# Reordering of the step schedule: early weight splits, softmax finishing steps and top-k rounds

A Trainium2 kernel in raw Bass, reviewed for correctness before it was run.

## The reference

~~~python
import math
import jax, jax.numpy as jnp
from jax import lax
import numpy as np
D_MODEL = 1024
BATCH = 1
SEQ = 512
DEPTH = 1
CHUNK = 64
Q_BLOCK = 128
EPS = 1e-6
H_A = 4
DH_A = 64
W_A = H_A * 2 * DH_A
H_B = 8
DH_B = 64
W_B = H_B * DH_B
H_I = 4
D_I = 64
TOPK_MAX = 256
N_MEM = 256
H_X = 4
DH_X = D_MODEL // H_X
N_GROUPS = 4
EXP_PER_GROUP = 8
N_EXPERTS = N_GROUPS * EXP_PER_GROUP
TOP_K_INNER = 2
D_EXPERT = 512
MOE_BLOCK = 256
IN_WIDTHS = (H_A * 2 * DH_A, H_A * 2 * DH_A, H_A * 2 * DH_A, H_B * DH_B, DH_B, DH_B, H_I * D_I, D_I, H_I)
D_IN = sum(IN_WIDTHS)
IN_SPLITS = tuple(sum(IN_WIDTHS[:i + 1]) for i in range(len(IN_WIDTHS) - 1))
kernel_name = "hybrid_diff_dsa_hiermoe_block"
def rms_norm(x, g):
    xf = x.astype(jnp.float32)
    y = xf * lax.rsqrt(jnp.mean(xf * xf, axis=-1, keepdims=True) + EPS)
    return (y * g.astype(jnp.float32)).astype(x.dtype)
def alibi_slopes(n):
    return jnp.asarray([2.0 ** (-8.0 * (i + 1) / n) for i in range(n)], dtype=jnp.float32)
def to_blocks(a):
    b, s = a.shape[:2]
    a = a.reshape((b, s // Q_BLOCK, Q_BLOCK) + a.shape[2:])
    return jnp.moveaxis(a, 1, 0)
def from_blocks(o):
    o = jnp.moveaxis(o, 0, 1)
    return o.reshape((o.shape[0], o.shape[1] * o.shape[2]) + o.shape[3:])
def chunk_allowed(t, s):
    return (t[:, None] // CHUNK) >= (s[None, :] // CHUNK)
def diff_attention(q, k, v, lam, slopes):
    s_len = q.shape[1]
    pos = jnp.arange(s_len, dtype=jnp.int32)
    scale = DH_A ** -0.5
    def one_block(args):
        q_blk, t = args
        sc = jnp.einsum('bqhmd,bshmd->bhmqs', q_blk, k).astype(jnp.float32) * scale
        dist = jnp.abs(t[:, None] - pos[None, :]).astype(jnp.float32)
        sc = sc - slopes[None, :, None, None, None] * dist
        sc = jnp.where(chunk_allowed(t, pos), sc, -jnp.inf)
        p = jax.nn.softmax(sc, axis=-1)
        a = p[:, :, 0] - lam * p[:, :, 1]
        return jnp.einsum('bhqs,bshe->bqhe', a.astype(v.dtype), v)
    o = lax.map(one_block, (to_blocks(q), pos.reshape(-1, Q_BLOCK)))
    return from_blocks(o)
def dsa_attention(q, k, v, q_idx, k_idx, w_idx, slopes, k_sel):
    s_len = q.shape[1]
    pos = jnp.arange(s_len, dtype=jnp.int32)
    scale = DH_B ** -0.5
    gather = jax.vmap(lambda arr, ii: arr[ii])
    def one_block(args):
        q_blk, qi_blk, wi_blk, t = args
        dots = jnp.einsum('bqhd,bsd->bqhs', qi_blk, k_idx).astype(jnp.float32)
        isc = jnp.einsum('bqhs,bqh->bqs', jax.nn.relu(dots), wi_blk.astype(jnp.float32))
        isc = jnp.where(chunk_allowed(t, pos)[None], isc, -jnp.inf)
        top_val, top_idx = lax.top_k(isc, k_sel)
        valid = top_val > -jnp.inf
        k_g = gather(k, top_idx)
        v_g = gather(v, top_idx)
        sc = jnp.einsum('bqhd,bqkd->bhqk', q_blk, k_g).astype(jnp.float32) * scale
        dist = jnp.abs(t[None, :, None] - top_idx).astype(jnp.float32)
        sc = sc - slopes[None, :, None, None] * dist[:, None]
        sc = jnp.where(valid[:, None], sc, -jnp.inf)
        p = jax.nn.softmax(sc, axis=-1)
        return jnp.einsum('bhqk,bqkd->bqhd', p.astype(v.dtype), v_g)
    o = lax.map(one_block, (to_blocks(q), to_blocks(q_idx), to_blocks(w_idx), pos.reshape(-1, Q_BLOCK)))
    return from_blocks(o)
def memory_cross_attention(xn, memn, w_cq, w_ckv, w_co):
    b, s, d = xn.shape
    m = memn.shape[1]
    q = (xn @ w_cq).reshape(b, s, H_X, DH_X)
    k, v = jnp.split((memn @ w_ckv).reshape(m and b, m, 2, H_X, DH_X), 2, axis=2)
    k, v = k[:, :, 0], v[:, :, 0]
    sc = jnp.einsum('bshd,bmhd->bhsm', q, k).astype(jnp.float32) * (DH_X ** -0.5)
    p = jax.nn.softmax(sc, axis=-1)
    o = jnp.einsum('bhsm,bmhd->bshd', p.astype(v.dtype), v).reshape(b, s, d)
    return o @ w_co
def hier_moe(x2, w_group, b_group, w_router, b_router, w1, w3, w2):
    n, d = x2.shape
    g_logits = (x2 @ w_group).astype(jnp.float32) + b_group.astype(jnp.float32)
    p_group = jax.nn.softmax(g_logits, axis=-1)
    g_idx = jnp.argmax(g_logits, axis=-1).astype(jnp.int32)
    p_g = jnp.take_along_axis(p_group, g_idx[:, None], axis=1)[:, 0]
    e_logits = ((x2 @ w_router).astype(jnp.float32) + b_router.astype(jnp.float32)).reshape(n, N_GROUPS, EXP_PER_GROUP)
    e_in = jnp.take_along_axis(e_logits, g_idx[:, None, None], axis=1)[:, 0]
    top_p, top_i = lax.top_k(jax.nn.softmax(e_in, axis=-1), TOP_K_INNER)
    gate = p_g[:, None] * top_p / jnp.sum(top_p, axis=-1, keepdims=True)
    expert = g_idx[:, None] * EXP_PER_GROUP + top_i.astype(jnp.int32)
    flat_e = expert.reshape(-1)
    n_assign = flat_e.shape[0]
    flat_tok = jnp.repeat(jnp.arange(n, dtype=jnp.int32), TOP_K_INNER)
    flat_gate = gate.reshape(-1)
    order = jnp.argsort(flat_e)
    sorted_e = flat_e[order]
    counts = jnp.bincount(flat_e, length=N_EXPERTS).astype(jnp.int32)
    padded = (counts + MOE_BLOCK - 1) // MOE_BLOCK * MOE_BLOCK
    pad_end = jnp.cumsum(padded)
    pad_start = pad_end - padded
    start = jnp.cumsum(counts) - counts
    rank = jnp.arange(n_assign, dtype=jnp.int32) - start[sorted_e]
    dest = pad_start[sorted_e] + rank
    n_blocks = -(-n_assign // MOE_BLOCK) + N_EXPERTS
    n_slots = n_blocks * MOE_BLOCK
    slot_tok = jnp.full((n_slots,), n, dtype=jnp.int32).at[dest].set(flat_tok[order])
    slot_gate = jnp.zeros((n_slots,), jnp.float32).at[dest].set(flat_gate[order])
    block_expert = jnp.minimum(
        jnp.searchsorted(pad_end, jnp.arange(n_blocks, dtype=jnp.int32) * MOE_BLOCK, side='right'),
        N_EXPERTS - 1).astype(jnp.int32)
    x_pad = jnp.concatenate([x2, jnp.zeros((1, d), x2.dtype)], axis=0)
    def expert_block(args):
        tok, gte, e = args
        xb = x_pad[tok]
        hb = jax.nn.silu(xb @ w1[e]) * (xb @ w3[e])
        return (hb @ w2[e]) * gte[:, None].astype(x2.dtype)
    y_slots = lax.map(expert_block, (slot_tok.reshape(n_blocks, MOE_BLOCK),
                                     slot_gate.reshape(n_blocks, MOE_BLOCK), block_expert))
    y = jnp.zeros((n + 1, d), x2.dtype).at[slot_tok].add(y_slots.reshape(n_slots, d))
    return y[:n]
def setup_inputs(seed: int = 0) -> dict:
    key = jax.random.key(seed)
    ks = jax.random.split(key, 32)
    def nrm(k, shape, scale):
        return jax.random.normal(k, shape, jnp.float32) * scale
    def gain(k, shape):
        return 1.0 + 0.02 * jax.random.normal(k, shape, jnp.float32)
    L, D = DEPTH, D_MODEL
    return {
        "x": nrm(ks[0], (BATCH, SEQ, D), 1.0),
        "mem": nrm(ks[1], (BATCH, N_MEM, D), 1.0),
        "mix_norm": gain(ks[2], (L, D)),
        "w_in": nrm(ks[3], (L, D, D_IN), D ** -0.5),
        "lam_q1": nrm(ks[4], (L, DH_A), 0.1),
        "lam_k1": nrm(ks[5], (L, DH_A), 0.1),
        "lam_q2": nrm(ks[6], (L, DH_A), 0.1),
        "lam_k2": nrm(ks[7], (L, DH_A), 0.1),
        "diff_subln": gain(ks[8], (L, 2 * DH_A)),
        "w_branch_a": nrm(ks[9], (L, W_A, D), W_A ** -0.5),
        "w_branch_b": nrm(ks[10], (L, W_B, D), W_B ** -0.5),
        "w_gate": nrm(ks[11], (L, D, 2 * D), D ** -0.5),
        "b_gate": nrm(ks[12], (L, 2 * D), 0.02),
        "w_out": nrm(ks[13], (L, D, D), D ** -0.5),
        "cross_norm": gain(ks[14], (L, D)),
        "mem_norm": gain(ks[15], (L, D)),
        "w_cq": nrm(ks[16], (L, D, D), D ** -0.5),
        "w_ckv": nrm(ks[17], (L, D, 2 * D), D ** -0.5),
        "w_co": nrm(ks[18], (L, D, D), D ** -0.5),
        "ffn_norm": gain(ks[19], (L, D)),
        "w_group": nrm(ks[20], (L, D, N_GROUPS), D ** -0.5),
        "b_group": nrm(ks[21], (L, N_GROUPS), 0.01),
        "w_router": nrm(ks[22], (L, D, N_EXPERTS), D ** -0.5),
        "b_router": nrm(ks[23], (L, N_EXPERTS), 0.01),
        "w1": nrm(ks[24], (L, N_EXPERTS, D, D_EXPERT), D ** -0.5),
        "w3": nrm(ks[25], (L, N_EXPERTS, D, D_EXPERT), D ** -0.5),
        "w2": nrm(ks[26], (L, N_EXPERTS, D_EXPERT, D), D_EXPERT ** -0.5),
        "final_norm": gain(ks[27], (D,)),
    }
def reference(x, mem, mix_norm, w_in, lam_q1, lam_k1, lam_q2, lam_k2, diff_subln, w_branch_a, w_branch_b,
              w_gate, b_gate, w_out, cross_norm, mem_norm, w_cq, w_ckv, w_co, ffn_norm, w_group, b_group,
              w_router, b_router, w1, w3, w2, final_norm):
    b, s, d = x.shape
    k_sel = min(TOPK_MAX, s // 4)
    slopes_a = alibi_slopes(H_A)
    slopes_b = alibi_slopes(H_B)
    h = x
    for l in range(DEPTH):
        lambda_init = 0.8 - 0.6 * math.exp(-0.3 * l)
        xn = rms_norm(h, mix_norm[l])
        q_a, k_a, v_a, q_b, k_b, v_b, q_i, k_i, w_i = jnp.split(xn @ w_in[l], IN_SPLITS, axis=-1)
        lam = (jnp.exp(jnp.sum(lam_q1[l].astype(jnp.float32) * lam_k1[l].astype(jnp.float32)))
               - jnp.exp(jnp.sum(lam_q2[l].astype(jnp.float32) * lam_k2[l].astype(jnp.float32)))
               + lambda_init)
        y_a = diff_attention(q_a.reshape(b, s, H_A, 2, DH_A), k_a.reshape(b, s, H_A, 2, DH_A),
                             v_a.reshape(b, s, H_A, 2 * DH_A), lam, slopes_a)
        y_a = (rms_norm(y_a, diff_subln[l]) * (1.0 - lambda_init)).reshape(b, s, W_A)
        y_b = dsa_attention(q_b.reshape(b, s, H_B, DH_B), k_b, v_b,
                            q_i.reshape(b, s, H_I, D_I), k_i,
                            w_i * (H_I ** -0.5 * D_I ** -0.5), slopes_b, k_sel).reshape(b, s, W_B)
        gates = jax.nn.sigmoid((xn @ w_gate[l]).astype(jnp.float32) + b_gate[l].astype(jnp.float32)).astype(h.dtype)
        g_a, g_b = jnp.split(gates, 2, axis=-1)
        merged = g_a * (y_a @ w_branch_a[l]) + g_b * (y_b @ w_branch_b[l])
        h = h + merged @ w_out[l]
        h = h + memory_cross_attention(rms_norm(h, cross_norm[l]), rms_norm(mem, mem_norm[l]),
                                       w_cq[l], w_ckv[l], w_co[l])
        y_f = hier_moe(rms_norm(h, ffn_norm[l]).reshape(b * s, d), w_group[l], b_group[l],
                       w_router[l], b_router[l], w1[l], w3[l], w2[l])
        h = h + y_f.reshape(b, s, d)
    return rms_norm(h, final_norm)
_drawn_inputs = setup_inputs
def setup_inputs(seed=0):
    import zlib
    import numpy as np
    out = dict(_drawn_inputs(seed))
    spreads = {}
    factors = {'lam_q2': 2.759,
     'b_gate': 4.429,
     'cross_norm': 6.169,
     'mem_norm': 8.0,
     'b_group': 56.736,
     'b_router': 33.808,
     'final_norm': 9.706,
     'ffn_norm': 8.0}
    for name, (base, spread) in spreads.items():
        noise = np.random.default_rng([zlib.crc32(name.encode()), seed]).standard_normal(out[name].shape)
        drawn = base * np.exp(spread * noise) if base else spread * noise
        out[name] = __import__('jax').numpy.asarray(drawn.astype(out[name].dtype))
    for name, factor in factors.items():
        out[name] = (out[name] * factor).astype(out[name].dtype)
    return out
~~~

## The kernel before

This version passed the check below.

Parts that the change does not touch are left out, as marked.

~~~python
import math
import concourse.bass as bass
from concourse import mybir
EPS = 1e-6
D = 1024
SEQ = 512
P = 128
KT = D // P
TT = SEQ // P
CHUNK = 64
H_A, DH_A = 4, 64
H_B, DH_B = 8, 64
H_I, D_I = 4, 64
K_SEL = min(256, SEQ // 4)
N_MEM = 256
MT = N_MEM // P
H_X = 4
DH_X = D // H_X
NG, EPG = 4, 8
NE = NG * EPG
DE = 512
BLK = 64
TOPK = 2
MAX_OVER = SEQ * TOPK // (BLK + 1) + 1
N_BLOCKS = -(-(NE + MAX_OVER + 1) // 2) * 2
NQ = N_BLOCKS // 2
NOQ = NQ - NE // 2
NONE_AT = 2048
LAMBDA_INIT = 0.8 - 0.6 * math.exp(-0.3 * 0)
BIG = 1e30
TAKEN = -3e38
NROUND = K_SEL // 8
C_QA, C_KA, C_VA = 0, 512, 1024
C_QB, C_KB, C_VB = 1536, 2048, 2112
C_QI, C_KI, C_WI = 2176, 2432, 2496
def build(nc, x, mem, mix_norm, w_in, lam_q1, lam_k1, lam_q2, lam_k2, diff_subln, w_branch_a, w_branch_b,
# ... lines 37 to 39 left out
    ACT, ALU, AX = mybir.ActivationFunctionType, mybir.AluOpType, mybir.AxisListType
# ... lines 41 to 47 left out
    KB = 1024
    R_RAW = region(48 * KB)
    R_W = region(32 * KB)
    R_A = region(32 * KB)
    R_B = region(32 * KB)
    R_C = region(41 * KB)
    R_H = region(16 * KB)
    R_S = region(8 * KB - 1200)
    WORK1, DIST, ZERO = R_S, R_S + KB, R_S + 3 * KB
    small_at = [4 * KB]
    WCH = 2048
# ... lines 59 to 61 left out
    E_SLOTS = [R_A, R_RAW + 32 * KB, R_B, R_RAW, R_RAW + 16 * KB, R_W, R_W + 16 * KB, R_B + 16 * KB, R_A + 16 * KB]
    NS = len(E_SLOTS)
# ... lines 64 to 98 left out
    RT = 1988
# ... lines 100 to 108 left out
    XT = [at(f"XT{b}", [P, KT, P], f32, R_C, (24, 8)[b] * KB) for b in (0, 1)]
    sg = at("sg", [P, DE], f32, R_C, 20 * KB)
    Hs = at("Hs", [P, DE], f32, R_C, 22 * KB)
    HT = at("HT", [P, 4, P], f32, R_C, 28 * KB)
# ... lines 113 to 115 left out
    S = at("S", [P, SEQ], f32r, R_C, 39 * KB)
# ... lines 117 to 153 left out
            n *= s
        t = at(name, shape, dtype, R_S, small_at[0])
        small_at[0] += -(-n // 32) * 32
        assert small_at[0] <= 8 * KB - 1200, small_at
        return t
    work = [None, at("work1", [P, 256], f32, WORK1), at("work2", [P, 384], f32, R_RAW, 44 * KB),
            at("work3", [P, 512], f32, R_RAW, 46 * KB)]
    dist = at("dist", [P, SEQ], f32, DIST)
    ident = small("ident", [P, P])
    cols = small("cols", [P, 49])
    wi = small("wi", [P, TT, H_I])
    ones_f = at("ones_f", [P, P], f32, ZERO)
    neglam = small("neglam", [P, 4])
    ss = small("ss", [P, 16])
    rs = small("rs", [P, 16])
    nw = small("nw", [P, 16])
    vv = small("vv", [P, 16])
    sqr = small("sqr", [P, 16])
    nmax = small("nmax", [P, 3, 4])
    ssum = small("ssum", [P, 3, 4])
    rsum = small("rsum", [P, 3, 4])
    top8 = small("top8", [P, 8])
    g12 = small("g12", [P, TOPK, TT])
    slot_f = small("slot_f", [P, TOPK * TT])
    twice = small("twice", [P, TOPK * TT])
    x_at = small("x_at", [P, NE // 2], i32)
    lane_col = small("lane_col", [P, 1])
    pair_slots = small("pair_slots", [P, NE // 2])
    pair_gates = small("pair_gates", [P, NE // 2])
    gate_part = [small(f"gate_part{i}", [P, TOPK * TT], bf16) for i in range(3)]
    gate_rest = small("gate_rest", [P, TOPK * TT])
    lane = small("lane", [P, P])
    lane2 = at("lane2", [P, P], f32, ZERO, 512)
    odd_e = small("odd_e", [P, NE])
    gain_x = small("gain_x", [P, KT])
    pairs = small("pairs", [P, NQ])
    p_col = small("p_col", [P, 1])
    tile_col = small("tile_col", [P, TOPK * TT])
    blocks_o = small("blocks_o", [P, 2 * NOQ])
    over_i = small("over_i", [P, 1 + MAX_OVER], i32)
    crows = at("crows", [49, P], f32, R_RAW, 32 * KB)
    lamr = at("lamr", [P, 4, DH_A], f32, R_RAW, 34 * KB)
    lamp = at("lamp", [P, 2, DH_A], f32, R_RAW, 36 * KB)
    rt_at = [0]
    def rview(*shape):
        n = 1
        for s in shape:
            n *= s
        v = rt[:, rt_at[0]:rt_at[0] + n]
        rt_at[0] += n
        assert rt_at[0] <= RT
        return v if len(shape) == 1 else v.rearrange("p (a b) -> p a b", b=shape[1])
    rview(64)
    r_iota, r_iotam = rview(NE), rview(NE)
    r_log, r_el, r_tmp = rview(TT, NG + NE), rview(TT, NE), rview(TT, NE)
    r_oh2 = rview(TOPK * TT, NE)
    r_oh = [r_oh2[:, 0:TT, :], r_oh2[:, TT:, :]]
    r_gmax, r_m1, r_m2, r_least, r_gsum, r_e2, r_d2 = (rview(TT) for _ in range(7))
    r_goh, r_gdif, r_gexp = rview(TT, NG), rview(TT, NG), rview(TT, NG)
    r_rank = rview(TT + 1, NE)
    r_over, r_one, r_end, r_base, r_first, r_rest = (rview(NE) for _ in range(6))
    r_full = rview(SEQ // BLK - 1, NE)
    r_cmp = rview(MAX_OVER, NE)
    r_list = rview(1 + MAX_OVER)
    xrows = nc.dram_tensor("xrows", (SEQ, D), f32).ap()
    ps = [nc.alloc_psum_tensor(f"ps{b}", [P, 512], f32) for b in range(8)]
    win = w_in[0].rearrange("(k p) n -> p k n", p=P)
    wg = w_gate[0].rearrange("(k p) n -> p k n", p=P)
    wa = w_branch_a[0].rearrange("(k p) n -> p k n", p=P)
    wb = w_branch_b[0].rearrange("(k p) n -> p k n", p=P)
    wo = w_out[0].rearrange("(k p) n -> p k n", p=P)
    wcq = w_cq[0].rearrange("(k p) n -> p k n", p=P)
    wckv = w_ckv[0].rearrange("(k p) n -> p k n", p=P)
    wco = w_co[0].rearrange("(k p) n -> p k n", p=P)
    chunks = []
    def fm_chunk(src, c0):
        chunks.append((256, [(src[:, :, c0:c0 + 256], 0, KT, 0, 256)]))
        return len(chunks) - 1
    def tm_chunks(src, c0):
        for half in (0, 1):
            chunks.append((512, [(src[:, 4 * half:4 * half + 4, c0:c0 + 512], 0, 4, 0, 512)]))
        return len(chunks) - 2
    chunks.append((128, [(win[:, :, c:c + 64], 0, KT, o, 64) for o, c in ((0, C_KB), (64, C_KI))]))
    CH_K = 0
    chunks.append((68, [(win[:, :, C_VB:C_VB + 64], 0, KT, 0, 64), (win[:, :, C_WI:C_WI + 4], 0, KT, 64, 4)]))
    CH_VBWI = 1
    CH_QI = fm_chunk(win, C_QI)
    CH_QA = [fm_chunk(win, C_QA + 256 * j) for j in (0, 1)]
    CH_KA = [fm_chunk(win, C_KA + 256 * j) for j in (0, 1)]
    CH_VA = tm_chunks(win, C_VA)
    CH_QB = [fm_chunk(win, C_QB + 256 * j) for j in (0, 1)]
    CH_G = [fm_chunk(wg, 256 * j) for j in range(8)]
    CH_BR = []
    for j in range(4):
        chunks.append((256, [(wa[:, :, 256 * j:256 * j + 256], 0, 4, 0, 256),
                             (wb[:, :, 256 * j:256 * j + 256], 4, 8, 0, 256)]))
        CH_BR.append(len(chunks) - 1)
    CH_WO = [tm_chunks(wo, 512 * n) for n in (0, 1)]
    CH_CK = [fm_chunk(wckv, 256 * j) for j in range(4)]
    CH_CV = [tm_chunks(wckv, D + 512 * n) for n in (0, 1)]
    CH_CQ = [fm_chunk(wcq, 256 * j) for j in range(4)]
    CH_CO = [tm_chunks(wco, 512 * n) for n in (0, 1)]
    NCH = len(chunks)
    RING = 3
    raw_dmas = [0] * RING
    raw_need = []
    for n, (_, parts) in enumerate(chunks):
        raw_dmas[n % RING] += len(parts)
        raw_need.append(16 * raw_dmas[n % RING])
    def chunk_cols(n):
        ncol, parts = chunks[n]
        return ncol * max(k1 for _, _, k1, _, _ in parts)
    A_UNITS = [("A", qt, hd) for qt in range(TT) for hd in range(H_A)]
    B_UNITS = [("B", qt, pair) for qt in range(TT) for pair in range(H_B // 2)]
    UNITS = A_UNITS + B_UNITS
    steps = [("norm", "x"), ("cols",), ("split", 0)]
    steps += [("xT", k) for k in range(KT)] + [("split", 1)]
    def fm(n, js=(0, 1)):
        for j in js:
            steps.append(("fm", n, j))
        if n + 2 < NCH:
            steps.append(("split", n + 2))
    def tm(n, kind, between=()):
        steps.append(("tm", n, kind, 0))
        steps.append(("split", n + 2))
        steps.extend(between)
        steps.append(("tm", n, kind, 1))
        steps.extend([("tmout", n, kind)])
        if n + 3 < NCH:
            steps.append(("split", n + 3))
    fm(CH_K, (0,))
    steps.append(("vbwi",))
    steps.append(("split", CH_VBWI + 2))
    steps += [("fm", CH_QI, 0), ("vbwiT",), ("fm", CH_QI, 1), ("split", CH_QI + 2), ("lambda",)]
    selecting = [("index", qt, hd) for qt in range(1, TT) for hd in range(H_I)]
    selecting += [("topk", qt, r) for qt in range(1, TT) for r in range(NROUND)]
    def select(n=2):
        steps.extend(selecting[:n])
        del selecting[:n]
    for n in CH_QA + CH_KA:
        for j in (0, 1):
            steps.append(("fm", n, j))
            if j == 1:
                steps.append(("split", n + 2))
            select(4 if selecting[0][:2] != ("topk", 2) else 3)
    steps.append(("tm", CH_VA, "va", 0))
    select(5)
    steps += [("split", CH_VA + 2), ("score", 0), ("score", 1), ("tm", CH_VA, "va", 1)]
    select(5)
    steps += [("tmout", CH_VA, "va"), ("split", CH_VA + 3)]
    steps += [("exp", 0), ("exp", 1), ("score", 2)]
    for n in CH_QB:
        steps.append(("fm", n, 0))
        if n == CH_QB[1]:
            steps.append(("fin", 0))
        select(2)
        steps.append(("fm", n, 1))
        steps.append(("split", n + 2))
        select(2)
    gate_tiles = [(CH_G[g // 2], g % 2) for g in range(2 * KT)]
    for u in range(len(UNITS)):
        steps.append(("tr", u))
        if u + 1 < len(UNITS):
            steps.append(("fin", u + 1))
        if u + 3 < len(UNITS):
            _, qt, _ = UNITS[u + 3]
            assert not any(q <= qt for _, q, _ in selecting) or UNITS[u + 3][0] == "A"
            steps.append(("score", u + 3))
        if u + 2 < len(UNITS):
            steps.append(("exp", u + 2))
        if u % 4 == 0 and u:
            steps.append(("split", CH_G[u // 4 - 1] + 2))
        if u < 2 * len(gate_tiles):
            n, j = gate_tiles[u // 2]
            steps.append(("fm" if u % 2 else "fm_half", n, j))
        steps.append(("av", u))
        if u < 2 * TT or u >= len(A_UNITS):
            select(1)
        if u == len(UNITS) - 2:
            steps.append(("yanorm",))
    n = CH_BR[0]
    steps += [("sigmoid", 0), ("merge_b", n, 0)] + [("yT", "a", j) for j in range(4)] + [("merge_b", n, 1)]
    steps += [("split", CH_G[-1] + 2)] + [("sigmoid", i) for i in range(1, KT // 2)]
    for n in CH_BR:
        for j in (0, 1):
            steps += [("merge_b", n, j)] if n > CH_BR[0] else []
            steps += [("merge_a", n, j), ("merge", n, j)]
        steps.append(("split", n + 2))
    steps.append(("norm", "mem"))
    tm(CH_WO[0], "wo0")
    n = CH_WO[1]
    steps += [("tm", n, "wo1", 0), ("split", n + 2)] + [("mT", k) for k in range(KT // 2)]
    steps += [("tm", n, "wo1", 1), ("tmout", n, "wo1")] + [("mT", k) for k in range(KT // 2, KT)]
    steps.append(("split", n + 3))
    pieces = [("h1sum", t) for t in range(TT)] + [("h1root",)] + [("h1scale", t) for t in range(TT)]
    for n in CH_CK:
        for j in (0, 1):
            steps += [("fm", n, j)] + ([("split", n + 2)] if j else []) + [pieces.pop(0)]
    tm(CH_CV[0], "vc0", between=pieces)
    n = CH_CV[1]
    steps += [("tm", n, "vc1", 0), ("split", n + 2)] + [("cT", k) for k in range(KT // 2)]
    steps += [("tm", n, "vc1", 1), ("tmout", n, "vc1")] + [("cT", k) for k in range(KT // 2, KT)]
    steps.append(("split", n + 3))
    fm(CH_CQ[0])
    for hx in range(1, H_X):
        n = CH_CQ[hx]
        steps.append(("fm", n, 0))
        if hx == 1:
            steps.append(("cscore", 0))
        if hx >= 2:
            steps.append(("cav", hx - 2))
        steps += [("cfin", hx - 1), ("fm", n, 1), ("ctr", hx - 1), ("split", n + 2), ("cscore", hx)]
    steps += [("cav", H_X - 2), ("cfin", H_X - 1)]
    n = CH_CO[0]
    steps += [("tm", n, "co0", 0), ("ctr", H_X - 1), ("tm_last", n, "co0"), ("split", n + 2), ("cav", H_X - 1),
              ("tm", n, "co0", 1), ("tmout", n, "co0"), ("split", n + 3)]
    steps += [("tm", CH_CO[1], "co1", 0)]
    steps += [("co", 0), ("co", 1), ("fT", 0), ("hv", 0), ("hv", 1), ("hc", 0), ("hc", 1), ("hx", 0), ("co", 2), ("fT", 1),
              ("hv", 2), ("hx", 1), ("co", 3), ("hc", 2), ("logits", 0), ("fT", 2), ("hv", 3), ("fT", 3), ("hx", 2),
              ("logits", 1), ("hc", 3), ("hx", 3), ("logits", 2), ("logits", 3)]
    steps = [s for s in steps if s[0] != "split" or s[1] < NCH]
    steps += [("norm", "h2"), ("rank",), ("x_at",)]
    use, fills = {}, [0]
    def fill(*key):
        use[key] = (fills[0] % 8, fills[0] // 8)
        fills[0] += 1
    for s in steps:
        kind = s[0]
        if kind == "fm_half":
            fill("fm", *s[1:])
        elif s in use:
            continue
        elif kind in ("cols", "xT", "mT", "cT", "fm", "vbwi", "vbwiT", "index", "yT", "rank", "x_at", "av"):
            fill(*s)
        elif kind == "fT":
            for half in (0, 1):
                fill(*s, half)
        elif s == ("logits", 0):
            fill("logits")
        elif kind == "tm" and s[3] == 0:
            for t in range(MT if s[2][:2] == "vc" else TT):
                fill("tm", s[1], t)
        elif kind in ("score", "tr"):
            u = UNITS[s[1]]
            for m in range(1 if (kind, u[0]) == ("tr", "A") else 2):
                fill(kind, s[1], m)
        elif kind in ("merge_a", "merge_b"):
            fill("merge", *s[1:], "ab".index(kind[-1]))
        elif kind in ("cscore", "ctr", "cav"):
            for m in (0, 1):
                fill(*s, m)
    bank_uses = [max([n + 1 for b, n in use.values() if b == bank] or [0]) for bank in range(8)]
    sem = nc.alloc_semaphore
    bank_full = [sem(f"bank_full{b}") for b in range(8)]
    bank_free = [sem(f"bank_free{b}") for b in range(8)]
    raw_loaded = [sem(f"raw_loaded{s}") for s in range(RING)]
    e_loaded = [sem(f"e_loaded{s}") for s in range(NS)]
    w_hi, w_lo, half_used = sem("w_hi"), sem("w_lo"), sem("half_used")
    in_loaded, mem_loaded, h_loaded, gain_loaded = (sem(n) for n in ("in_loaded", "mem_loaded", "h_loaded", "gain_loaded"))
    x_loaded = [sem(f"x_loaded{t}") for t in range(TT)]
    const_done, keys_copied = sem("const_done"), sem("keys_copied")
    lam_sum, lam_exp = sem("lam_sum"), sem("lam_exp")
    router_scaled, h2_rooted = sem("router_scaled"), sem("h2_rooted")
    n_sum, n_mean, n_root, n_out = (sem(n) for n in ("norm_sum", "norm_mean", "norm_root", "norm_out"))
    act_hi = sem("act_hi")
    index_added = sem("index_added")
    max_done, exp_done, fin_done = sem("max_done"), sem("exp_done"), sem("fin_done")
    sum_inverted = sem("sum_inverted")
    sig_done, mg_sum, mg_high, mg_low = sem("sig_done"), sem("mg_sum"), sem("mg_high"), sem("mg_low")
    cmax_done, cfin_done = sem("cmax_done"), sem("cfin_done")
    onehots, route_in, route_exp = sem("onehots"), sem("route_in"), sem("route_exp")
    slots_done = sem("slots_done")
    dve_chain, act_chain, pool_chain = sem("dve_chain"), sem("act_chain"), sem("pool_chain")
    blk_loaded, xt_done, xt_kept, e_wused = sem("blk_loaded"), sem("xt_done"), sem("xt_kept"), sem("e_wused")
    sg_done, gg_done, h_done, turned, ht_kept = sem("sg_done"), sem("gg_done"), sem("h_done"), sem("turned"), sem("ht_kept")
    y_half, yh_kept, yl_kept, s_done = sem("y_half"), sem("yh_kept"), sem("yl_kept"), sem("s_done")
    comb_made, comb_added = sem("comb_made"), sem("comb_added")
    over_loaded, over_pe, over_act, over_dve = (sem(f"over_{n}") for n in ("loaded", "pe", "act", "dve"))
    xf_stored, x_tab, x_found = sem("xf_stored"), sem("x_tab"), sem("x_found")
    diag_made, rows_made, gate_tab, gates_found = sem("diag_made"), sem("rows_made"), sem("gate_tab"), sem("gates_found")
    rows_spread = sem("rows_spread")
    cleared = sem("cleared")
    over_seen, over_clear, over_tab, over_chain = sem("over_seen"), sem("over_clear"), sem("over_tab"), sem("over_chain")
    over_found, over_x, over_link = sem("over_found"), sem("over_x"), sem("over_link")
    over_read = sem("over_read")
    u_half, out_by_root, out_rooted, out_done = (sem(n) for n in ("u_half", "out_by_root", "out_rooted", "out_done"))
    out_scaled = [sem(f"out_scaled{t}") for t in range(TT)]
    NORMS, SUM_UPTO, OUT_UPTO, NORM_NO = {}, {}, {}, {}
    roots = [0]
    for name, tiles in (("x", TT), ("ya", 1), ("mem", MT), ("h1", TT), ("h2", TT), ("out", TT)):
        NORM_NO[name] = roots[0] + 1
        roots[0] += {"x": TT // 2, "h2": TT, "out": TT // 2}.get(name, 1)
        NORMS[name] = tiles
        OUT_UPTO[name] = sum(NORMS.values())
        SUM_UPTO[name] = sum(n for a, n in NORMS.items() if a != "ya")
    T_NO = {}
    for s in steps:
        if s[0] in ("xT", "yT", "mT", "cT") or s[0] == "av" and UNITS[s[1]][0] == "B":
            T_NO[s] = len(T_NO) + 1
    def kv(qt):
        return P * (qt + 1)
    halves = [s[1] for s in steps if s[0] == "tm" and s[3] == 0]
    def used_when(n):
        if n in halves:
            return half_used, halves.index(n) + 1
        if n - 1 in halves:
            key = ("tm", n - 1, (MT if n - 1 in CH_CV else TT) - 1)
        elif n == CH_VBWI:
            key = ("vbwi",)
        elif n == CH_K:
# ... lines 464 to 469 left out
    MERGES = [s for s in steps if s[0] == "merge"]
    LAST_CAV = ("cav", H_X - 1, 1)
    NPAIR = NE // 2
    SEQ_W = []
# ... lines 474 to 477 left out
    W_AT = {ec: n for n, ec in enumerate(SEQ_W)}
    def both_used(p, c):
        return W_AT[2 * p + 1, c] + 1
    HALVED = [(0, 0), (0, 1), (0, 2), (1, 0), (1, 1), (NPAIR - 1, 1), (NPAIR - 1, 2)]
    LOADS, PLACE, LAST_OF = [], {}, {}
# ... lines 483 to 496 left out
    for e, c in SEQ_W:
        if e % 2 or c % 2:
            continue
        if (e // 2, c // 2) in HALVED:
# ... lines 501 to 505 left out
    COMB = [(t, n) for t in range(TT) for n in (0, 1)]
    NC = len(COMB)
    COMB_BANK = [(6, 3, 4, 5)[i % 4] for i in range(NC)]
    def comb_bank(p, j):
        return (6, 3, 7, 1)[j % 4] if p == NPAIR - 2 and j >= NC // 2 else COMB_BANK[j]
    LAST_COMB = [(0, 0), (1, 0), (0, 1), (1, 1), (2, 0), (2, 1), (3, 0), (3, 1)]
    U_BANK = [2, 0]
    OUT_ACT = 1
    LAST_BANK = [6, 3, 1, 2, 0, 7, 4, 5]
# ... lines 515 to 518 left out
    def expert_src(e, c, n):
        v = (w1v, w3v, w2v)[c // 2]
        if c >= 4 and isinstance(e, int) and e // 2 == NPAIR - 1:
            v = w2v_last
        rows = 4 if c < 4 else 2
# ... lines 524 to 534 left out
    with block:
        @block.sync
        def _(sp):
# ... lines 538 to 559 left out
            for s in steps:
                if s == ("norm", "h2"):
# ... lines 562 to 569 left out
                    for n in (1, 2):
                        load_place(n)
                elif s[0] == "split":
                    if s[1] == 0:
                        for n in range(RING - 1):
# ... lines 575 to 590 left out
            load_place(NS - 1)
            for n in range(2 * NS, len(LOADS)):
                sp.wait_ge(e_wused, LOADS[n][-1])
                load_expert(n)
            sp.wait_ge(slots_done, 1)
            n_over = sp.value_load(over_i[0:1, 0:1], min_val=0, max_val=MAX_OVER)
            with sp.If(n_over > 0):
                with sp.Fori(NE, n_over + NE) as i:
                    e = sp.value_load(over_i[0:1, bass.ds(i - (NE - 1), 1)], min_val=0, max_val=NE - 1)
                    sp.wait_ge(e_wused, len(SEQ_W))
                    sp.wait_ge(over_pe, i * 5 - (NE * 5 - 1))
                    for c in range(6):
# ... lines 603 to 608 left out
        def _(pool):
# ... lines 610 to 626 left out
            for dst, pattern, base, up in ((pairs, [[2 * BLK, NQ]], 0, 0), (odd_e, [[0, NE // 2], [1, 2]], 0, 0), (p_col, [[0, 1]], 0, 1),
                                           (tile_col, [[0, TOPK], [P, TT]], -NONE_AT, 0),
                                           (blocks_o, [[1, 2], [2, NOQ]], 0, 0)):
                pool.iota(dst[:, :], pattern=pattern, base=base, channel_multiplier=up, allow_small_or_imprecise_dtypes=True)
            pool.wait_ge(mg_low, len(MERGES))
            pool.dma_start(mrow[:, :, :], mem[0].rearrange("(t p) n -> p t n", p=P)).then_inc(mem_loaded, 16)
            pool.dma_start(h[:, :, :], x[0].rearrange("(t p) n -> p t n", p=P)).then_inc(h_loaded, 16)
# ... lines 634 to 672 left out
        def _(act):
# ... lines 674 to 685 left out
            def norm(name):
# ... lines 687 to 693 left out
                for t in range(NORMS[name]):
# ... lines 695 to 698 left out
                    act.activation(junk_raw[:, :], src[:, t, :], ACT.Square, accum_out=ss[:, t:t + 1]).then_inc(n_sum, 1)
                    if name == "x" and t % 2:
                        root(name, slice(t - 1, t + 1), t // 2)
                if name != "x":
# ... lines 703 to 708 left out
            for s in steps:
# ... lines 710 to 743 left out
                elif kind == "h1root":
                    root("h1", slice(0, TT))
                elif kind == "split":
                    n = s[1]
                    act.wait_ge(raw_loaded[n % RING], raw_need[n])
# ... lines 749 to 768 left out
                elif kind == "fm":
# ... lines 770 to 783 left out
                    elif n in CH_KA:
                        act.activation(kaT[:, 2 * CH_KA.index(n) + j, :], p[:, :], ACT.Copy).then_inc(freed(*s), 1)
                    elif n in CH_QB:
                        act.activation(qbT[:, 2 * CH_QB.index(n) + j, :], p[:, :], ACT.Copy,
                                       scale=DH_B ** -0.5).then_inc(freed(*s), 1)
                    elif n in CH_G:
# ... lines 790 to 799 left out
                elif kind == "vbwiT":
                    p = tile_of(*s)[:, 0:TT * 68].rearrange("p (t n) -> p t n", n=68)
                    act.activation(wi[:, :, :], p[:, :, 64:68], ACT.Copy, scale=H_I ** -0.5 * D_I ** -0.5)
                    act.activation(vb[:, :, :], p[:, :, 0:64], ACT.Copy).then_inc(freed(*s), 1)
                elif kind == "tmout" and s[2] in ("va", "vc0", "vc1"):
                    n, what = s[1:]
                    for t in range(MT if what != "va" else TT):
# ... lines 807 to 816 left out
                elif kind == "exp":
                    u = s[1]
                    _, qt, _ = UNITS[u]
                    for m in (0, 1):
                        act.wait_ge(max_done, 2 * u + m + 1)
                        b = sbuf[u % 3][m][:, 0:kv(qt)]
                        act.activation(b, b, ACT.Exp, bias=nmax[:, u % 3, m:m + 1],
                                       accum_out=ssum[:, u % 3, m:m + 1]).then_inc(exp_done, 1)
                elif kind == "fin" and UNITS[s[1]][0] == "B":
                    u = s[1]
                    qt = UNITS[u][1]
                    act.wait_ge(sum_inverted, u - len(A_UNITS) + 1)
                    for m in (0, 1):
                        b = sbuf[u % 3][m][:, 0:kv(qt)]
                        ins = act.activation(b, b, ACT.Copy, scale=rsum[:, u % 3, m:m + 1])
                    ins.then_inc(fin_done, 1)
                elif kind == "tr":
                    u = s[1]
                    br, qt, _ = UNITS[u]
                    for m in range(1 if br == "A" else 2):
                        p = tile_of("tr", u, m)
# ... lines 838 to 841 left out
                elif kind == "av":
                    u = s[1]
                    br, qt, j = UNITS[u]
                    if br == "A":
                        p = tile_of(*s)
# ... lines 847 to 966 left out
        def _(dve):
# ... lines 968 to 981 left out
            def inverse_root(name, n, c, step=0):
                v, r, w = vv[:, c], rs[:, c], nw[:, c]
                if name != "x" and step == 0:
                    dve.wait_ge(n_out, OUT_UPTO[name] - NORMS[name])
                dve.tensor_scalar(v, ss[:, c], 1.0 / n, EPS, ALU.mult, ALU.add).then_inc(n_mean, 1)
# ... lines 987 to 1010 left out
            for s in steps:
                kind = s[0]
                if kind == "norm" and s[1] != "h2":
                    norm(s[1])
                elif kind == "lambda":
# ... lines 1016 to 1027 left out
                elif kind == "h1scale":
                    t = s[1]
                    dve.tensor_scalar(hn[:, t, :], h[:, t, :], rs[:, t:t + 1], None, ALU.mult).then_inc(n_out, 1)
                elif kind == "split":
                    n = s[1]
                    w = chunk_cols(n)
# ... lines 1034 to 1068 left out
                elif kind == "score":
                    u = s[1]
                    br, qt, j = UNITS[u]
                    for m in (0, 1):
                        if br == "A" or qt == 0:
                            d = dist[:, SEQ - kv(qt):SEQ]
                        else:
# ... lines 1076 to 1078 left out
                        b = sbuf[u % 3][m][:, 0:kv(qt)]
                        if u >= 3 and m == 0:
                            tile_of("tr", u - 3, 0 if UNITS[u - 3][0] == "A" else 1)
                        dve.scalar_tensor_tensor(b, d, -slope, p[:, 0:kv(qt)], ALU.mult, ALU.add).then_inc(freed("score", u, m), 1)
                        copied("score", u, m)
                        dve.tensor_reduce(nmax[:, u % 3, m:m + 1], b, AX.X, ALU.max, negate=True).then_inc(max_done, 1)
                elif kind == "fin":
                    u = s[1]
                    br, qt, _ = UNITS[u]
                    dve.wait_ge(exp_done, 2 * u + 2)
                    if u >= 3:
# ... lines 1090 to 1098 left out
                elif kind == "av":
                    u = s[1]
                    br, qt, j = UNITS[u]
                    if br == "B":
                        c = slice(P * qt, P * qt + P)
# ... lines 1104 to 1106 left out
                elif kind == "yanorm":
                    copied("av", len(A_UNITS) - 1)
                    inverse_root("ya", 2 * DH_A, slice(0, 16))
                    y = ya[:, :, :].rearrange("p t (j n) -> p (t j) n", n=P)
# ... lines 1111 to 1156 left out
                elif kind == "norm":
                    pass
                elif kind == "tmout" and s[2][:2] in ("wo", "co"):
                    n, what = s[1:]
                    half = int(what[2])
# ... lines 1162 to 1179 left out
                elif kind == "cav":
                    hx = s[1]
                    for m in (0, 1):
                        dve.wait_ge(act_hi, len(T_NO) + 2 * hx + m + 1)
                        dve.tensor_tensor(oT_lo[:, 2 * hx + m, :], tile_of("cav", hx, m)[:, :],
                                          oT_hi[:, 2 * hx + m, :].bitcast(f32), ALU.subtract).then_inc(freed("cav", hx, m), 1)
# ... lines 1186 to 1402 left out
        def _(pe):
# ... lines 1404 to 1420 left out
            def pair_table(o, one_lane, lanes, values):
                for j in range(TOPK * TT):
                    for v in values:
                        ins = pe.matmul(o, one_lane[:, j, lanes], v[:, j, :], start=(j == 0 and v is values[0]),
                                        stop=(j == TOPK * TT - 1 and v is values[-1]))
                return ins
            IDLE_BANK = [b for b in range(8) if b not in [use[k][0] for k in (("logits",), ("rank",), ("x_at",))]][0]
# ... lines 1428 to 1430 left out
            for s in steps:
                kind = s[0]
                if kind == "cols":
# ... lines 1434 to 1436 left out
                    for t in range(TT):
# ... lines 1438 to 1441 left out
                        for k in range(KT - 1):
                            ins = pe.transpose(opened("xT", k)[:, P * t:P * t + P], xrow[:, t, P * k:P * k + P], ident[:, :])
                            if t == TT - 1:
                                ins.then_inc(full("xT", k), 1)
                elif s[0] == "xT" and s[1] < KT - 1:
                    pass
                elif kind == "fT":
# ... lines 1449 to 1483 left out
                elif kind in ("fm", "fm_half"):
# ... lines 1485 to 1495 left out
                    if halved:
                        ks = range(KT // 2) if kind == "fm_half" else range(KT // 2, KT)
                    o = (ps[use["fm", n, j][0]] if halved and kind == "fm" else opened("fm", n, j))[:, 0:ncol]
                    ahi, alo = wview(n)
                    c = slice(P * j, P * j + P)
                    for k in ks:
                        if j == 0 and n in (CH_K, CH_CK[0], CH_CQ[0]):
                            copied(src, k)
                        ins = product(o, ahi[:, k, c], alo[:, k, c], bhi[:, k, :], blo[:, k, :], k == 0, k == KT - 1)
                    if kind == "fm":
                        ins.then_inc(full(*s), 1)
                elif kind == "vbwi":
                    pe.wait_ge(w_lo, CH_VBWI + 1)
                    o = opened(*s)
                    ahi, alo = wview(CH_VBWI)
                    for k in range(KT):
                        ins = product(o[0:DH_B + H_I, :], ahi[:, k, :], alo[:, k, :], xT_hi[:, k, :], xT_lo[:, k, :],
# ... lines 1513 to 1521 left out
                elif kind == "tm":
# ... lines 1523 to 1537 left out
                    for ts, ks in passes:
                        if what == "co0" and half and ks[0] == 2:
                            for m in (0, 1):
                                copied("cav", H_X - 1, m)
                        for t in ts:
                            o = opened("tm", n, t) if half == 0 else ps[use[("tm", n, t)][0]]
                            a = slice(P * t, P * t + P)
                            for k in ks:
                                kk = 4 * half + k
                                ins = product(o[:, :], ahi[:, kk, a], alo[:, kk, a], bhi[:, k, :], blo[:, k, :],
                                              kk == 0, kk == KT - 1)
                            if half == 1 and ks[-1] == 3:
                                ins.then_inc(full("tm", n, t), 1)
                    if half == 0 and what != "co0":
                        ins.then_inc(half_used, 1)
                elif kind == "tm_last":
# ... lines 1554 to 1571 left out
                elif kind == "score":
                    u = s[1]
                    br, qt, j = UNITS[u]
                    if (qt, j) == (0, 0):
                        for n in CH_QA + CH_KA if br == "A" else CH_QB:
                            for jj in (0, 1):
                                copied("fm", n, jj)
# ... lines 1579 to 1583 left out
                elif kind == "tr":
                    u = s[1]
                    br, qt, _ = UNITS[u]
                    pe.wait_ge(fin_done, u + 1)
                    for m in range(1 if br == "A" else 2):
# ... lines 1589 to 1592 left out
                elif kind == "av":
                    u = s[1]
                    br, qt, j = UNITS[u]
                    if u == 0:
                        for t in range(TT):
# ... lines 1598 to 1610 left out
                elif kind in ("merge_a", "merge_b"):
                    _, n, j = s
                    m = "ab".index(kind[-1])
                    if m and j == 0:
                        pe.wait_ge(w_lo, n + 1)
                    if n == CH_BR[0] and j == 0:
                        if m:
                            copied("av", len(UNITS) - 1)
                        else:
                            for jj in range(4):
# ... lines 1621 to 1711 left out
            def last_up(c):
# ... lines 1713 to 1716 left out
                for half in (0, 1):
                    h0 = DE // 2 * half
                    for k in range(4):
                        kk = 4 * (c % 2) + k
                        for m, (slot, first, _) in enumerate(at_):
                            rows = slice(BLK * m, BLK * m + BLK)
                            ins = pe.matmul(ps[U_BANK[half]][rows, 0:DE // 2], XT[p % 2][:, kk, rows],
                                            eraw[slot][:, first + 512 * k + h0:first + 512 * k + h0 + DE // 2],
                                            start=(kk == 0), stop=(kk == KT - 1))
                            if k == 3 and half:
                                ins.then_inc(e_wused, 1)
                            elif kk == KT - 1 and m:
                                ins.then_inc(u_half, 1)
            def turn_last(half):
# ... lines 1731 to 1742 left out
            def down(p, c):
# ... lines 1744 to 1746 left out
                pe.wait_ge(ht_kept, p + 2 if (p, c) == (NPAIR - 1, 5) else p + 1)
                if c == 4 and p:
                    pe.wait_ge(comb_added, NC * p if p < NPAIR - 1 else NC * p - NC // 2)
                for n, f in [(0, 0), (1, 0), (0, 1), (1, 1)] if c == 4 else [(0, 0), (0, 1), (1, 0), (1, 1)]:
# ... lines 1751 to 1765 left out
            def combine_half(p, half):
                pe.wait_ge(s_done, 2 * p + 2)
                pe.wait_ge(yl_kept, 2 * p + 2)
                for j in range(NC // 2 * half, NC // 2 * (half + 1)):
                    if half and comb_bank(p, j) == COMB_BANK[j]:
                        pe.wait_ge(comb_added, NC * p + j - NC // 2 + 1)
                    combine(*COMB[j], comb_bank(p, j))
# ... lines 1773 to 1812 left out
            for b in range(8):
                if bank_uses[b] and b != use["x_at",][0]:
                    pe.wait_ge(bank_free[b], bank_uses[b])
            pe.wait_ge(x_found, 1)
# ... lines 1817 to 1869 left out
_INS = ["x", "mem", "mix_norm", "w_in", "lam_q1", "lam_k1", "lam_q2", "lam_k2", "diff_subln", "w_branch_a",
        "w_branch_b", "w_gate", "b_gate", "w_out", "cross_norm", "mem_norm", "w_cq", "w_ckv", "w_co", "ffn_norm",
        "w_group", "b_group", "w_router", "b_router", "w1", "w3", "w2", "final_norm"]
def kernel(**inputs):
# ... lines 1874 to 1878 left out
    for name in _INS:
        a = np.ascontiguousarray(inputs[name])
        arrays[f"in_{name}"] = a
        args[name] = nc.dram_tensor(f"in_{name}", a.shape, mybir.dt.from_np(a.dtype), kind="ExternalInput").ap()
    out = nc.dram_tensor("out", (1, SEQ, D), mybir.dt.float32, kind="ExternalOutput").ap()
# ... lines 1884 to 1886 left out
~~~

## The change

The change retunes the static step list that all engines but GpSimd walk, so that the Vector and Scalar engines have less work on the critical path around the start of attention. The split of the first query weight chunk is queued ahead of the key projection. The finishing step of attention unit 1 moves into the last query projection, before the attention loop. The remaining top-k rounds are spread over units that do not already carry a weight split.

~~~diff
--- before.py
+++ after.py
@@ -280,11 +280,11 @@
         steps.append(("tm", n, kind, 1))
         steps.extend([("tmout", n, kind)])
         if n + 3 < NCH:
             steps.append(("split", n + 3))
+    steps.append(("split", CH_VBWI + 2))
     fm(CH_K, (0,))
     steps.append(("vbwi",))
-    steps.append(("split", CH_VBWI + 2))
     steps += [("fm", CH_QI, 0), ("vbwiT",), ("fm", CH_QI, 1), ("split", CH_QI + 2), ("lambda",)]
     selecting = [("index", qt, hd) for qt in range(1, TT) for hd in range(H_I)]
     selecting += [("topk", qt, r) for qt in range(1, TT) for r in range(NROUND)]
     def select(n=2):
@@ -307,14 +307,16 @@
         if n == CH_QB[1]:
             steps.append(("fin", 0))
         select(2)
         steps.append(("fm", n, 1))
+        if n == CH_QB[1]:
+            steps.append(("fin", 1))
         steps.append(("split", n + 2))
         select(2)
     gate_tiles = [(CH_G[g // 2], g % 2) for g in range(2 * KT)]
     for u in range(len(UNITS)):
         steps.append(("tr", u))
-        if u + 1 < len(UNITS):
+        if 0 < u < len(UNITS) - 1:
             steps.append(("fin", u + 1))
         if u + 3 < len(UNITS):
             _, qt, _ = UNITS[u + 3]
             assert not any(q <= qt for _, q, _ in selecting) or UNITS[u + 3][0] == "A"
@@ -326,9 +328,9 @@
         if u < 2 * len(gate_tiles):
             n, j = gate_tiles[u // 2]
             steps.append(("fm" if u % 2 else "fm_half", n, j))
         steps.append(("av", u))
-        if u < 2 * TT or u >= len(A_UNITS):
+        if u % 4 and (u < 3 * TT or u >= len(A_UNITS)):
             select(1)
         if u == len(UNITS) - 2:
             steps.append(("yanorm",))
     n = CH_BR[0]
~~~

## The check

The check is the build for the chip, then a run in the instruction-level simulator with its race detector on. The run must end, and the outputs must be finite and agree with the reference within bounds. The ways it can end:

A. it passes
B. a data race: two accesses to the same memory (SBUF, PSUM or DRAM) that nothing orders, a PSUM bank conflict among them
C. a semaphore race: a wait that different increments can meet, or an increment or clear that is not ordered with a wait and can change what the wait sees
D. deadlock or hang: instructions wait on each other for ever, whether the build finds the cycle, the simulator stops, or the run times out
E. NaN or inf turns up in an output or on the way
F. wrong values: finite, but they differ from the reference by more than the check allows
G. a read of memory that was never written or still holds another tile's data, or an access out of bounds
H. the build refuses the kernel: no space, an operand or instruction that the hardware rules do not allow, or a check of the builder such as low-precision accumulation
I. the chip stops the program with an error

## The review, before the run

**Split order (least trust).** `CH_K`, `CH_VBWI`, `CH_QI` and `CH_QA[0]` are chunks 0, 1, 2 and 3. The moved line is `("split", 3)`. `fm(CH_K, (0,))` itself appends `("fm", 0, 0)` and then `("split", 2)`. The old order of splits was 0, 1, 2, 3, 4. The new one is 0, 1, 3, 2, 4, so chunk 3 is split before chunk 2 on every engine that walks `steps`.

The synchronisation is a count that stands for a chunk number. The visible waits are `pe.wait_ge(w_lo, CH_VBWI + 1)` and `pe.wait_ge(w_lo, n + 1)`, so "w_lo is at least n+1" is read as "chunk n is ready". That holds only if splits run in index order. The "fm" wait is not shown but must follow the same convention.

Trace:
- Splits 0 and 1 give w_lo = 2. PE runs `fm 0 0` and `vbwi`; neither needs a later split.
- ACT reaches split 3. Two W slots fit in `R_W`, so it needs chunk 1's slot, released by `used_when` through the `("vbwi",)` key. It then raises w_hi to 3.
- DVE at split 3 presumably waits for w_hi ≥ 4. ACT can supply this by going on through the `fm 0 0` copy and split 2. DVE then writes chunk 3's low half and w_lo becomes 3.
- PE at `fm 2 0` waits for w_lo ≥ 3, which split 3 has just met. It reads `alo` in W slot 0 while DVE has still to do split 2, which writes that same low half. Nothing orders this read and write.

The raw ring breaks in the same way. With `RING = 3`, chunks 2 and 5 share a slot. SP primes `RING - 1` chunks at split 0, so its walk evidently loads chunk n+2 at split n. At the new third split it would load chunk 5 once w_lo ≥ 3, meant to say that chunk 2 was consumed. DVE's split 2 may still be reading that slot for raw minus high. The DMA write and the read are unordered.

**Can it hang instead?** `vbwi` needs only w_lo ≥ 2 and a free bank. Chunk 3's raw load is issued at split 1, so split 3 has its input. A cycle arises only if ACT's `fm 0 0` work waits for DVE's part of that step, since DVE would stand at split 3 waiting for ACT's split 2. The usual pattern (`act_hi`, then DVE subtracts and frees) goes from ACT to DVE, so this is less likely, but the lines are hidden.

**Semaphore race.** w_hi comes only from ACT and w_lo only from DVE, in program order. On `raw_loaded[2]`, load 5 follows w_lo = 3. If DVE waits for w_hi ≥ 4, that is already after ACT's split 2 saw load 2 complete. The failing order is therefore over memory.

**fin.** `fin 0` and `fin 1` now come before the loop. `0 < u < len(UNITS) - 1` adds fin 2 to 31, each once and in order. `fin 1` needs `exp_done` ≥ 4; `exp 0` and `exp 1` are earlier steps. `tr` still waits for `fin_done` ≥ u + 1. Safe.

**sbuf ring.** `score 3` still waits on `tr 0` before rewriting `sbuf[0]`. Safe.

**Top-k count.** There are 12 index steps and 48 top-k steps, 60 in all. Before the loop 31 + 10 + 8 = 49 are taken, leaving 11, all for qt = 3. The new condition takes one at u = 1, 2, 3, 5, 6, 7, 9, 10, 11, 17 and 18: exactly 11. The list is empty long before the qt = 3 B unit is scored at u = 25, so the assert holds.

**PSUM banks.** `fin`, `split` and `topk` take no fill, so the bank sequence and `bank_uses` do not change. Safe.

**Shapes, numerics, space.** No operand, tile or formula changes.

The first hunk is the doubtful place. The low half of W slot 0 and the third raw slot each have a reader and a writer that the index-based count no longer separates.

A 5%, B 73%, C 4%, D 12%, E 1%, F 3%, G 1%, H 1%, I 0%

Forecast: B

## The result

The version failed with a data race.

~~~text
RaceCondition: Single-core race (core 0)
WRITE(raw2_51) without proper synchronization with prior op READ(raw2_51) which is DVE instruction #28, but this WRITE is only synchronized with DVE instructions through #27. The current op is SDMA packets on HWDGE queue of SP (qSPDynamicHW) engines 0,1,2,3,4,5,6,7,8,9,10,11,12,13,14,15 (#16 on engine 0).
Prior Instruction I-2129 : DVE TensorTensor wait:S[w_hi]>=3 out=[dt.float32r@wlo0_54_set:[[2048, 128], [1, 2048]]] in=[dt.float32@raw2_51_set:[[2048, 128], [1, 2048]], dt.float32@whi0_52_set:[[2048, 128], [1, 2048]]] op=AluOpType.subtract  update:S[w_lo]++1
Current Instruction I-227 :  SP DMACopy wait:S[w_lo]>=3 out=[dt.float32@raw2_51_set:[[2048, 128], [256, 8], [1, 256]]] in=[dt.float32@in_w_in_set+512:[[2500, 128], [320000, 8], [1, 256]]] queue=qSPDynamicHW mode=Copy oob_is_err=True cce_op=AluOpType.bypass single_packet=False ant_dge_precooked=True  update:S[raw_loaded2]+=16
~~~

## The repair

A later version passed the same check. Against the failing version:

~~~diff
--- before.py
+++ after.py
@@ -275,21 +275,19 @@
             steps.append(("split", n + 2))
     def tm(n, kind, between=()):
         steps.append(("tm", n, kind, 0))
         steps.append(("split", n + 2))
         steps.extend(between)
         steps.append(("tm", n, kind, 1))
         steps.extend([("tmout", n, kind)])
         if n + 3 < NCH:
             steps.append(("split", n + 3))
-    steps.append(("split", CH_VBWI + 2))
-    fm(CH_K, (0,))
-    steps.append(("vbwi",))
+    steps += [("split", CH_K + 2), ("fm", CH_K, 0), ("vbwi",), ("split", CH_VBWI + 2)]
     steps += [("fm", CH_QI, 0), ("vbwiT",), ("fm", CH_QI, 1), ("split", CH_QI + 2), ("lambda",)]
     selecting = [("index", qt, hd) for qt in range(1, TT) for hd in range(H_I)]
     selecting += [("topk", qt, r) for qt in range(1, TT) for r in range(NROUND)]
     def select(n=2):
         steps.extend(selecting[:n])
         del selecting[:n]
     for n in CH_QA + CH_KA:
         for j in (0, 1):
             steps.append(("fm", n, j))
~~~

## Why

**The fault.** The added line `steps.append(("split", CH_VBWI + 2))` stands before `fm(CH_K, (0,))`. `CH_K` is 0 and `CH_VBWI` is 1, so it queues the split of chunk 3. The call to `fm` then appends `("fm", 0, 0)` and, because of `steps.append(("split", n + 2))`, the split of chunk 2. The splits now run 0, 1, 3, 2, 4, where the passing version ran 0, 1, 2, 3, 4.

`w_lo` is a plain counter, raised by one per split on the Vector engine. Its waits use it as a chunk number: a count of n + 1 is taken to mean that chunks 0 to n are done. That is true only while splits run in index order.

**How the message comes about.** The prior instruction subtracts `whi0` from `raw2`, writes `wlo0`, waits for `w_hi` ≥ 3 and raises `w_lo`. With a three-slot raw ring and an n + 1 wait, this is the split of chunk 2.

The current instruction is a DMA into `raw2` from `in_w_in` at offset 512, 256 columns wide. Column 512 is `C_KA`, and `CH_QA` takes chunks 3 and 4, so this is chunk 5, the next user of slot 5 % 3 = 2. Its wait is `w_lo` ≥ 3, meant to say that chunk 2 has been consumed.

In the failing order the first three increments of `w_lo` come from split 0, split 1 and split 3. The third releases the DMA while the Vector engine still has split 2 ahead of it. The tool says the same: the write is synchronised through #27, and the read is #28.

The Scalar engine also reads `raw2`. If split 3 on the Vector engine waits for `w_hi` ≥ 4, by the pattern of the printed wait, that read is ordered before the DMA. This fits the report naming only the Vector read.

**The repair.** The cure is `steps += [("split", CH_K + 2), ("fm", CH_K, 0), ("vbwi",), ("split", CH_VBWI + 2)]`. Chunk 2 is split first and chunk 3 goes back behind `vbwi`, so the order is 0, 1, 2, 3, 4 and the third increment again belongs to chunk 2. The explicit `("fm", CH_K, 0)` replaces the call to `fm`, which would have appended split 2 a second time.

The order that the waits assume is back and the diff changes no wait, so this cures the fault and does not merely hide it. It also keeps a third split ahead of the key projection, though of chunk 2. Putting the first hunk back as it was would also restore the index order; that combination with the other hunks is not run.

**Unrelated lines.** The early `("fin", 1)`, the condition `0 < u < len(UNITS) - 1` and the `u % 4` condition on `select(1)` are unchanged in the repaired version, which passed.

**Not settled.** The message does not say which step #27 is. Only one report is printed, so it does not show whether the tensor engine's read of `wlo0` for chunk 2 was also unordered. The message calls the read "prior", so it does not show that wrong data was read in that run.

## On a chip

Harm is possible on a chip: if chunk 5 lands before the Vector engine runs split 2, the low half becomes chunk 5's raw weights minus chunk 2's high half, and the index-query projection uses wrong weights without an error. This rests on the code, and on the Trainium skill page "Trainium Architecture — The Big Picture", which says that engines run in parallel, ordered only by semaphores, and that unsynchronised access to one memory is a real hazard. No run on a chip is shown, so whether the timing lets it happen is open.

## The review in hindsight

The review was right in letter and cause. The deciding step was to expand `fm(CH_K, (0,))`, see that it appends split 2 itself, and write out the order as 0, 1, 3, 2, 4. It then read the convention "w_lo is at least n+1" off two visible tensor-engine waits, took the hidden waits to follow it, and followed the count to the raw ring: "At the new third split it would load chunk 5 once w_lo ≥ 3". The tool printed exactly that pair: a DMA of chunk 5 waiting for `w_lo` ≥ 3 against the Vector read of chunk 2's slot.

It put the tensor engine's read of W slot 0 first and the raw ring second, while the tool reported the raw ring. The run does not decide whether the other pair is a race too.

Its assumption that the Vector engine waits for `w_hi` ≥ 4 at split 3 fits the printed `w_hi` ≥ 3 at split 2. The closed suspicions about `fin`, the score ring and the top-k count hold, since those lines are unchanged in the version that passed.

## What to carry to other kernels

When a semaphore counts completions but its waits are written from an item's index, the items must complete in index order. Any change that reorders a shared step list should be checked by writing out the new order of increments beside each wait that is computed from an index, for every ring that the count guards. Expand helper calls first, because a helper such as `fm` may append steps of its own and turn a move into a swap.
